# A change to a kernel

A Trainium2 kernel in Tile. Each change is traced through the code before it is run; then its result is given, and at the end why.

## The inputs

From the reference program:

~~~python
D_MODEL = 1024
BATCH = 1
SEQ = 1024
DEPTH = 1
A_GROUPS = 4
A_GROUP_DIM = 128
A_WIDTH = A_GROUPS * A_GROUP_DIM
A_CHUNK = 128
DN_HEADS = 4
DN_HEAD_DIM = 128
DN_WIDTH = DN_HEADS * DN_HEAD_DIM
DN_CONV = 5
DN_CHUNK = 64
MLA_HEADS = 4
MLA_Q_RANK = 384
MLA_KV_RANK = 256
MLA_NOPE = 128
MLA_ROPE = 64
MLA_V = 128
MLA_WIDTH = MLA_HEADS * MLA_V
ROPE_THETA = 10000.0
Q_BLOCK = 128
MAX_POS_OFFSET = 4096
N_BRANCH = 3
BRANCH_WIDTH = 512
D_FF = 2816
FFN_CONV = 3
RMS_EPS = 1e-6
LN_EPS = 1e-5
IN_SIZES = (2 * A_WIDTH, 3 * DN_WIDTH, DN_WIDTH, 2 * DN_HEADS, 2 * DN_HEADS,
            MLA_Q_RANK, MLA_KV_RANK, MLA_ROPE, N_BRANCH * D_MODEL)
N_IN = 2 * A_WIDTH + 3 * DN_WIDTH + DN_WIDTH + 4 * DN_HEADS + MLA_Q_RANK + MLA_KV_RANK + MLA_ROPE + N_BRANCH * D_MODEL
kernel_name = "hybrid_gmlp_deltanet_mla_encoder"
_first_inputs = setup_inputs
_narrow_inputs = setup_inputs
~~~

The reference program's inputs, by name, type and shape:

~~~text
x: float32 [1, 1024, 1024]
c: float32 [1, 1024]
positions: int32 [1, 1024]
w_ada: float32 [1, 1024, 6144]
b_ada: float32 [1, 6144]
norm_w: float32 [1, 4, 1024]
w_in: float32 [1, 1024, 6864]
b_gate: float32 [1, 3, 1024]
a_ln_w: float32 [1, 512]
a_ln_b: float32 [1, 512]
a_w_sp: float32 [1, 4, 128, 128]
a_b_sp: float32 [1, 4, 128]
dn_conv_w: float32 [1, 5, 1536]
dn_a_log: float32 [1, 2, 4]
dn_dt_bias: float32 [1, 2, 4]
dn_o_norm_w: float32 [1, 128]
mla_q_norm_w: float32 [1, 384]
mla_kv_norm_w: float32 [1, 256]
mla_w_uq: float32 [1, 384, 768]
mla_w_ukv: float32 [1, 256, 1024]
w_branch: float32 [1, 3, 512, 1024]
w_o: float32 [1, 1024, 1024]
ffn_w_up: float32 [1, 1024, 5632]
ffn_conv_w: float32 [1, 3, 5632]
ffn_conv_b: float32 [1, 5632]
ffn_w_down: float32 [1, 2816, 1024]
~~~

## The kernel

This version passes the check below. Parts that the changes do not touch are left out, as marked.

~~~python
import math
from contextlib import ExitStack
from itertools import chain
import numpy as np
import concourse.bass as bass
import concourse.tile as tile
from concourse import mybir
from concourse.masks import make_identity
F32 = mybir.dt.float32
F32R = mybir.dt.float32r
F16 = mybir.dt.float16
I32 = mybir.dt.int32
# ... lines 13 to 15 left out
PSUM = bass.MemoryType.PSUM
DRAM = bass.MemoryType.DRAM
P = 128
D = 1024
S = 1024
KT = D // P
NH = 4
DFF = 2816
# ... lines 24 to 26 left out
def prep(inp):
# ... lines 28 to 44 left out
    cols = [g * P for g in range(4)]
# ... lines 46 to 85 left out
class InOrder:
    def __init__(self, tc, eng):
        self.tc, self.eng, self.last = tc, eng, None
    def __getattr__(self, name):
        def call(*args, **kw):
            ins = getattr(self.eng, name)(*args, **kw)
            if self.last is not None:
                info = mybir.DependencyInfo(mybir.DependencyClass.NoSync, mybir.DependencyReason.DATA)
                self.tc.add_manual_dep(ins.ins, self.last, info, reason="order")
# ... lines 95 to 97 left out
class Tensor:
    def __init__(self, nc, tc):
        self.nc, self.tc, self.kept, self.last, self.t = nc, tc, False, None, 0.0
    def queue(self, ins, moving, passes):
        if self.kept and self.last is not None:
            info = mybir.DependencyInfo(mybir.DependencyClass.NoSync, mybir.DependencyReason.DATA)
            self.tc.add_manual_dep(ins.ins, self.last, info, reason="order")
# ... lines 105 to 107 left out
    def matmul(self, out, w, x, **kw):
        self.queue(self.nc.tensor.matmul(out, w, x, **kw), x, 4 if x.dtype == F32 else 1)
    def transpose(self, out, x, ident):
        self.queue(self.nc.tensor.transpose(out, x, ident), ident, 2)
def build(nc, tc, I, out, dbg=None, stop=None):
    V, A, G, SY = nc.vector, nc.scalar, nc.gpsimd, nc.sync
    T = Tensor(nc, tc)
    main = ExitStack()
    def pool(es, name, bufs=1, side="left", space=None):
        kw = dict(name=name, bufs=bufs)
        if space is not None:
            kw["space"] = space
        else:
            kw["side"] = side
        if space != DRAM:
            kw["reuse_waits"] = "tile"
        return es.enter_context(tc.tile_pool(**kw))
# ... lines 125 to 128 left out
    dram = pool(main, "dram", space=DRAM)
    def ctile(name, shape, dt=F32, src=None):
# ... lines 131 to 134 left out
    def r32(t):
        return t.bitcast(F32)
    def split(hi, lo, src, eng=None, keep=False):
        ins = A.copy(hi, src)
        if keep:
            tc.keep_in_program_order(ins)
        (eng or V).tensor_tensor(lo, src, r32(hi), op=ALU.subtract)
    def mm3(ps, wh, wl, xh, xl, start, stop):
        T.matmul(ps, wh, xh, start=start, stop=False)
        T.matmul(ps, wh, xl, start=False, stop=False)
        T.matmul(ps, wl, xh, start=False, stop=stop)
    ident = ctile("ident", [P, P])
# ... lines 147 to 162 left out
    psE = ExitStack()
    ps_mm = pool(psE, "ps_mm0", 8, space=PSUM)
# ... lines 165 to 173 left out
    def w_split(pl, src, shape, tag, bufs=2, rawbufs=2, parts=1, keep=False, raw=None):
        if raw is None:
            raw = pl.tile(shape, F32, tag=tag + "r", name=tag + "r", bufs=rawbufs)
# ... lines 177 to 185 left out
    with ExitStack() as es:
        xp = pool(es, "sx", side="right")
        tp = pool(es, "s0", side="right")
# ... lines 189 to 191 left out
        T.kept = True
# ... lines 193 to 195 left out
        junk = tp.tile([P, D], F32, tag="hf", name="junk", bufs=2)
        xs = []
        for t in range(KT):
            xs.append(xp.tile([P, D], F32, tag="x", name="x", bufs=6))
# ... lines 200 to 212 left out
            pt = ps_mm.tile([P, 512], F32, tag="mm", name="cb")
# ... lines 214 to 229 left out
            pts = [ps_mm.tile([P, 512], F32, tag="mm", name="xT") for _ in range(2)]
# ... lines 231 to 239 left out
        def nl_mm(t, k, ps, w, n):
            tk = slice(t * P, (t + 1) * P)
            wh, wl = [m[:, min(k, m.shape[1] - 1), :] for m in w]
# ... lines 243 to 249 left out
        def nl_tile():
            return ps_mm.tile([P, 512], F32, tag="mm", name="nl")
        nls = [nl_tile() for _ in range(KT)]
        mods = tp.tile([P, 2 * KT], F32, tag="mods", name="mods")
        raws, wn0 = [], []
        def wn_hi(k):
            raws.append(tp.tile([P, 480], F32, tag="wnr", name="wnr", bufs=2))
            SY.dma_start(raws[k], I["w_nl"][k])
            wn0.append([tp.tile([P, 1, 480], F32R, tag=f"wn{m}", name=f"wn{m}", bufs=3) for m in "hl"])
# ... lines 259 to 274 left out
            f = tp.tile([P, S], F32, tag="hf", name="hf", bufs=2)
# ... lines 276 to 285 left out
        T.kept = False
    def proj_t(f, evac):
        for _ in proj_steps(load_t(f), evac):
# ... lines 289 to 291 left out
    def proj_steps(w, evac):
        wh, wl = w
        for hf in range(2):
            ps = ps_mm.tile([P, 512], F32, tag="mm", name="pj")
# ... lines 296 to 313 left out
    def stile(name, shape, src=None):
# ... lines 315 to 323 left out
    lnb, gg = stile("lnb", [P, 8, 8]), stile("gg", [P, 8, 8])
# ... lines 325 to 328 left out
    A.activation(az, az, AF.Exp, scale=-1.0)
    tc.keep_in_program_order(A.activation(al_b, al_b, AF.Exp))
    A.activation(az, az, AF.Ln, bias=one1)
    V.scalar_tensor_tensor(az, zz, 0.0, az, op0=ALU.max, op1=ALU.add)
# ... lines 333 to 335 left out
    pt = ps_mm.tile([P, 512], F32, tag="mm", name="gps")
# ... lines 337 to 341 left out
    V.tensor_tensor(GLb, Gc, lnb, op=ALU.add)
# ... lines 343 to 348 left out
    psE = ExitStack()
    ps_mm = pool(psE, "ps_mm", 2, space=PSUM)
# ... lines 351 to 354 left out
    def ctile2(name, shape, dt=F32, src=None):
# ... lines 356 to 369 left out
    def dtile(tag, shape, dt=F32, bufs=1):
        return dp.tile(shape, dt, tag=tag, name=tag, bufs=bufs)
# ... lines 372 to 374 left out
    def conv_silu(h, which):
        w = dn_conv[:, h, which, :]
        raw = []
# ... lines 378 to 454 left out
            at = dtile("at", [P, 4, P], bufs=4)
# ... lines 456 to 573 left out
        V.tensor_scalar(ssq, ssq, RMS_EPS, None, op0=ALU.add)
# ... lines 575 to 585 left out
        V.tensor_tensor(o2, oss, oss, op=ALU.mult)
        V.tensor_tensor(so, so, o2, op=ALU.mult)
        V.tensor_scalar(so, so, 1.0 / (P * P), RMS_EPS, op0=ALU.mult, op1=ALU.add)
        G.tensor_tensor(so, so, mhalf[:, 0:8], op=ALU.pow)
        V.tensor_tensor(so, so, oss, op=ALU.mult)
        V.tensor_scalar(so, so, float(P) ** -0.5, None, op0=ALU.mult)
        for eng, n in ((V, 0), (G, 4)):
# ... lines 593 to 596 left out
        for hf in range(2):
# ... lines 598 to 610 left out
        def squares(src, n, keep=None):
# ... lines 612 to 631 left out
        for nm in ("Gp", "nGp", "rowL", "negr", "kds"):
# ... lines 633 to 652 left out
        for hf in range(2):
# ... lines 654 to 664 left out
        for hf in range(2):
# ... lines 666 to 678 left out
        for hf in range(2):
# ... lines 680 to 691 left out
    T.kept = True
# ... lines 693 to 699 left out
    for _ in fill:
        pass
    T.kept = False
# ... lines 703 to 713 left out
    gt2w = late.tile([P, D], F32, tag="gt2w", name="gt2w")
# ... lines 715 to 727 left out
    ADAB = 4
# ... lines 729 to 768 left out
    with ExitStack() as es:
        tp = pool(es, "sa", side="right")
# ... lines 771 to 782 left out
        for c in range(2):
            raw = vN[:, :, c * 256 : c * 256 + 256]
# ... lines 785 to 789 left out
        for c in range(2):
            for t in range(KT):
                ps = ps_mm.tile([P, 512], F32, tag="mm", name="av")
                tk = slice(t * P, (t + 1) * P)
                for k in range(KT):
                    wh, wl = wv[2 * c + k // 4]
# ... lines 796 to 826 left out
        for _ in range(8):
            next(zg[0], None)
        for g in range(4):
            u = us[g]
            for m in "hl":
                (oah if m == "h" else oal).append(ab.tile([P, S], F32R, tag=f"oa{m}{g}", name=f"oa{m}{g}"))
            if g % 2 == 0:
                ada_step()
            for hf in range(2):
# ... lines 836 to 841 left out
                sl = slice(hf * 512, hf * 512 + 512)
                V.tensor_tensor(mf, mf, u[:, sl], op=ALU.mult)
                split(oah[g][:, sl], oal[g][:, sl], mf)
                for _ in range(3):
                    if next(zg[0], 0) == 0:
                        next(zg[1], None)
        for z in zg:
            for _ in z:
                pass
    obp = pool(abE, "obp", side="right")
    obh = [obp.tile([P, S], F32R, tag=f"obh{k}", name=f"obh{k}") for k in range(4)]
    obl = [obp.tile([P, S], F32R, tag=f"obl{k}", name=f"obl{k}") for k in range(4)]
    xp = pool(abE, "xc", side="right")
    xc = []
    ssq = xp.tile([P, KT, 2], F32, tag="ssq", name="ssq")
    def c_norm(t, pl, jpl):
        x = pl.tile([P, 640], F32, tag="xc", name="xc", bufs=2)
        SY.dma_start(x, nl_d[t * P : (t + 1) * P, 16:656])
        junk = jpl.tile([P, 512], F32, tag="adaw", name="cj", bufs=ADAB if jpl is adp else 1)
        A.activation(junk[:, 0:384], x[:, 0:384], AF.Square, accum_out=ssq[:, t, 0:1])
        A.activation(junk[:, 0:256], x[:, 384:640], AF.Square, accum_out=ssq[:, t, 1:2])
        V.tensor_scalar(ssq[:, t, 0:1], ssq[:, t, 0:1], 1.0 / 384, RMS_EPS, op0=ALU.mult, op1=ALU.add)
        V.tensor_scalar(ssq[:, t, 1:2], ssq[:, t, 1:2], 1.0 / 256, RMS_EPS, op0=ALU.mult, op1=ALU.add)
        G.tensor_tensor(ssq[:, t, :], ssq[:, t, :], mhalf[:, 0:2], op=ALU.pow)
        V.tensor_scalar(x[:, 0:384], x[:, 0:384], ssq[:, t, 0:1], None, op0=ALU.mult)
        V.tensor_scalar(x[:, 384:640], x[:, 384:640], ssq[:, t, 1:2], None, op0=ALU.mult)
        xc.append(x)
    if True:
        for h in range(NH):
            z = (*zs, u0, zs[0])[h]
            if h >= 2:
# ... lines 873 to 875 left out
                for _ in z_steps(zs[1], h, z):
# ... lines 877 to 879 left out
            split(obh[h], obl[h], z)
            dump("obf", z, lambda x: x[h])
            dump("oaf", r32(oah[h]), lambda x: x[h])
    for _ in ada_it:
        pass
    inE.close()
    psE.close()
    pre = [w_split(wbp, I["w_br"][n, 0], [P, 4, P], "wb") for n in range(2)]
    psE = ExitStack()
    ps_mm = pool(psE, "ps_mm2", 6, space=PSUM)
    ps_dn = pool(psE, "ps_dn2", 2, space=PSUM)
    acc_d = dram.tile([KT, P, S], F32, tag="acc_d", name="acc_d")
    x1_d = dram.tile([S, D], F32, tag="x1_d", name="x1_d")
    peE = ExitStack()
# ... lines 894 to 900 stand in the diff
    clo = [cp.tile([P, S], F32R, tag=f"clo{k}", name=f"clo{k}") for k in range(5)]
    scE = ExitStack()
    tp = pool(scE, "sc")
    cs = tp.tile([P, 2, KT, 32], F32, tag="cs", name="cs")
    cw = tp.tile([P, 5], F32, tag="cw", name="cw")
    def rope(o1, o2, x1, x2, co, si, shape, tag, nb):
        ta = tp.tile(shape, F32, tag=tag + "a", name=tag + "a", bufs=nb)
        tb = tp.tile(shape, F32, tag=tag + "b", name=tag + "b", bufs=nb)
        V.tensor_tensor(o1, x1, co, op=ALU.mult)
        V.tensor_tensor(ta, x2, si, op=ALU.mult)
        V.tensor_tensor(o2, x2, co, op=ALU.mult)
        V.tensor_tensor(tb, x1, si, op=ALU.mult)
        G.tensor_tensor(o1, o1, ta, op=ALU.subtract)
        G.tensor_tensor(o2, o2, tb, op=ALU.add)
    def c_tab():
# ... lines 916 to 931 left out
        V.tensor_scalar(kn, kn, MAGIC, None, op0=ALU.add)
        V.tensor_scalar(kn, kn, MAGIC, None, op0=ALU.subtract)
        rest = 2 * math.pi
        for bits in (5, 10, 20, None):
            cc = rest if bits is None else math.floor(rest * 2**bits) / 2**bits
            rest -= cc
            V.scalar_tensor_tensor(cs, kn, -cc, cs, op0=ALU.mult, op1=ALU.add)
        V.tensor_scalar(cs[:, 0], cs[:, 0], math.pi / 2, None, op0=ALU.add)
        PIF = 3.1415925
        V.tensor_scalar(cs, cs, PIF, -PIF, op0=ALU.min, op1=ALU.max)
        A.activation(cs, cs, AF.Sin)
        cos, sin = cs[:, 0], cs[:, 1]
# ... lines 944 to 953 stand in the diff
            pb = ps_dn.tile([P, 512], F32, tag="dn", name="kpB")
# ... lines 955 to 963 stand in the diff
        cos, sin = cs[:, 0], cs[:, 1]
        for t in (2, 3):
            c_norm(t, tp, tp)
        wh, wl = w_split(tp, I["w_qp"], [P, 3, 256], "wqp", bufs=1, rawbufs=1, keep=True)
        yield LATC[2], None
        todo = []
        def to_head(n2, tk):
            pt = ps_dn.tile([P, 512], F32, tag="dn", name="qpT")
            for h in range(NH):
                T.transpose(pt[:, h * P : (h + 1) * P], r32(n2)[:, h].rearrange("p a c -> p (a c)"), ident)
            A.copy(qp[:, :, tk], pt.rearrange("p (h c) -> p h c", h=NH))
        for half in range(2):
            sl = slice(half * 512, half * 512 + 512)
            for k in range(5):
                pt = ps_dn.tile([P, 512], F32, tag="dn", name="cT")
                for j in range(4):
                    T.transpose(pt[:, j * P : (j + 1) * P], xc[half * 4 + j][:, k * P : (k + 1) * P], ident)
                A.activation(chi[k][:, sl], pt, AF.Copy, scale=cw[:, k : k + 1])
                V.scalar_tensor_tensor(clo[k][:, sl], pt, cw[:, k : k + 1], r32(chi[k])[:, sl], op0=ALU.mult, op1=ALU.subtract)
                yield LATC[4], None
            if half == 0:
                for t in range(4, KT):
                    c_norm(t, tp if t > 5 else xp, tp)
            for t in range(half * 4, half * 4 + 4):
                ps = ps_mm.tile([P, 512], F32, tag="mm", name="qpe")
                tk = slice(t * P, (t + 1) * P)
                for k in range(3):
                    mm3(ps[:, 0:256], chi[k][:, tk], clo[k][:, tk], wh[:, k, :], wl[:, k, :], k == 0, k == 2)
# ... lines 992 to 997 left out
                A.copy(n2[:, :, 0, :], rq)
                V.tensor_tensor(n2[:, :, 1, :], rq, r32(n2)[:, :, 0, :], op=ALU.subtract)
                todo.append((n2, tk))
                yield LATC[5], None
                if len(todo) > 1:
                    to_head(*todo.pop(0))
            yield LATC[3] if half == 0 else LATC[8], None
# ... lines 1005 to 1007 left out
    def load_up(pl, n, k, gb=3, wpl=None, raw=None):
        w = w_split(wpl or wbp, I["w_br"][n, k], [P, 4, P], "wb", raw=raw)
        return w, load_gate(pl, n, k, gb)
    def load_gate(pl, n, k, gb=3):
        g = pl.tile([P, S], F32, tag="g", name="g", bufs=gb)
# ... lines 1013 to 1015 left out
    def up_half(w, ps, xh, xl, hf):
        wh, wl = w
        for kt in range(4):
            for wt, x in ((wh, xh), (wh, xl), (wl, xh)):
                T.matmul(ps, wt[:, kt, :], x[kt][:, hf * 512 : hf * 512 + 512],
                         start=(kt == 0 and wt is wh and x is xh), stop=(kt == 3 and wt is wl))
                yield
    def up_steps(w, g, xh, xl):
        wh, wl = w
        pss = [ps_mm.tile([P, 512], F32, tag="mm", name="up") for _ in range(2)]
        for kt in range(4):
            for wt, x in ((wh, xh), (wh, xl), (wl, xh)):
                for hf in range(2):
                    T.matmul(pss[hf], wt[:, kt, :], x[kt][:, hf * 512 : hf * 512 + 512],
                             start=(kt == 0 and wt is wh and x is xh), stop=(kt == 3 and wt is wl))
# ... lines 1031 to 1033 left out
        for _ in it:
            pass
    def up_end(g, pss):
        for hf in range(2):
# ... lines 1038 to 1044 left out
        held = None
# ... lines 1046 to 1056 left out
    T.kept = True
# ... lines 1058 to 1062 left out
    for _ in fill:
        pass
    T.kept = False
    scE.close()
    suE.close()
    abE.close()
    wbE.close()
    kvE = ExitStack()
    kv = pool(kvE, "kv", side="right")
    def kvtile(nm):
        return kv.tile([P, S], F32R, tag="kv", name=nm, bufs=16)
    qoE = ExitStack()
    qo = pool(qoE, "qo", side="right")
    def qtile(nm):
        return qo.tile([P, S], F32R, tag="qo", name=nm, bufs=10)
    qnT, knT, vv = [], [], []
    with ExitStack() as es:
        tp = pool(es, "sh")
        def projc(src, kts, oh, ol, tag):
            wh, wl = w_split(tp, src, [P, len(kts), P], tag, bufs=1, rawbufs=1)
            for hf in range(2):
                sl = slice(hf * 512, hf * 512 + 512)
                ps = ps_mm.tile([P, 512], F32, tag="mm", name="pc")
                for n, k in enumerate(kts):
                    mm3(ps, wh[:, n, :], wl[:, n, :], chi[k][:, sl], clo[k][:, sl], n == 0, n == len(kts) - 1)
                split(oh[:, sl], ol[:, sl], ps)
        for h in range(NH):
            q2 = (qtile("qnh"), qtile("qnl"))
            projc(I["w_qn"][h], (0, 1, 2), q2[0], q2[1], "wqn")
            qnT.append(q2)
            k2 = (kvtile("knh"), kvtile("knl"))
            projc(I["w_kn"][h], (3, 4), k2[0], k2[1], "wkn")
            knT.append(k2)
            if h % 2 == 0:
                v2 = [[kvtile("vv").rearrange("p (t c) -> p t c", t=4) for _ in range(2)] for _ in range(2)]
                wh, wl = w_split(tp, I["w_v"][h // 2], [P, 2, 256], "wvv", bufs=1, rawbufs=1)
                for t in range(KT):
                    ps = ps_mm.tile([P, 512], F32, tag="mm", name="vv")
                    tk = slice(t * P, (t + 1) * P)
                    for n in range(2):
                        mm3(ps[:, 0:256], chi[3 + n][:, tk], clo[3 + n][:, tk], wh[:, n, :], wl[:, n, :], n == 0, n == 1)
                    split(v2[0][t // 4][:, t % 4, :], v2[1][t // 4][:, t % 4, :], ps[:, 0:256])
                vv.append(v2)
    cE.close()
    psE.close()
    psE = ExitStack()
    ps_s = pool(psE, "ps_s", 2, space=PSUM)
    ps_t = pool(psE, "ps_t", 2, space=PSUM)
    ps_o = pool(psE, "ps_o", 2, space=PSUM)
    och, ocl = [], []
    scale = 192.0 ** -0.5
    mpE = ExitStack()
    wbc = pool(mpE, "wbc", side="right")
    sm = pool(mpE, "sm", side="right")
    first = []
    with ExitStack() as es:
        tp = pool(es, "sat")
        def scores(u, pns):
            h, qb = u // 8, u % 8
            tk = slice(qb * P, (qb + 1) * P)
            ps = ps_s.tile([P, S], F32, tag="s", name="s")
            for hf in range(2):
                sl = slice(hf * 512, hf * 512 + 512)
                o = ps[:, sl]
                T.matmul(o, qnT[h][0][:, tk], knT[h][0][:, sl], start=True, stop=False)
# ... lines 1128 to 1134 stand in the diff
            V.tensor_scalar(mx[:, 0:1], mx[:, 0:1], -scale, None, op0=ALU.mult)
            pn = tp.tile([P, S], F32, tag="pn", name="pn", bufs=4)
            A.activation(pn, ps, AF.Exp, bias=mx[:, 0:1], scale=scale, accum_out=mx[:, 1:2])
            V.reciprocal(mx[:, 1:2], mx[:, 1:2])
            V.tensor_scalar(pn, pn, mx[:, 1:2], None, op0=ALU.mult)
            pns.append(pn)
        def av_steps(u, pth, ptl):
            h, sl = u // 8, slice((u % 8) * P, (u % 8) * P + 256)
            vh, vl = vv[h // 2]
            vs = slice((h % 2) * P, (h % 2) * P + P)
            po = ps_o.tile([P, 512], F32, tag="o", name="po")
            for kt in range(KT):
                mm3(po[:, 0:256], vh[kt // 4][:, kt % 4, vs], vl[kt // 4][:, kt % 4, vs], pth[:, kt, :], ptl[:, kt, :], kt == 0, kt == KT - 1)
                if kt % 3 == 2:
                    yield
            split(och[h][:, sl], ocl[h][:, sl], po[:, 0:256])
        NU = NH * 8
        nxt, av = [], iter(())
        T.kept = True
        for u in range(2):
            drain(scores(u, nxt))
        for u in range(0, NU, 2):
            if u % 8 == 0:
                och.append(qtile("och"))
                ocl.append(qtile("ocl"))
# ... lines 1160 to 1166 left out
            for b in range(2):
                for hf in range(2):
                    next(fill, None)
                    pt = ps_t.tile([P, 512], F32, tag="t", name="pT")
                    for j in range(4):
                        T.transpose(pt[:, j * P : (j + 1) * P], cur[b][:, (hf * 4 + j) * P : (hf * 4 + j + 1) * P], ident)
                    os_ = (slice(None), slice(hf * 4, hf * 4 + 4), slice(b * P, b * P + P))
                    p4 = pt.rearrange("p (j c) -> p j c", j=4)
                    A.copy(pth[os_], p4)
                    V.tensor_tensor(ptl[os_], p4, r32(pth)[os_], op=ALU.subtract)
# ... lines 1177 to 1179 left out
        for k in range(2):
            raw = kv.tile([P, D], F32, tag="wor", name="wbr")[:, 0:512].rearrange("p (k c) -> p k c", k=4)
            w, g = load_up(sm, 2, k, 2, wbc, raw)
            first.append((w, g, ps_s.tile([P, S], F32, tag="s", name="upc")))
        halves = [[up_half(w, ps[:, hf * 512 : hf * 512 + 512], och, ocl, hf) for w, g, ps in first] for hf in range(2)]
        for it in (halves[0][0], av, halves[0][1], *halves[1]):
            drain(it)
        T.kept = False
        first = [(g, [ps[:, 0:512], ps[:, 512:S]]) for w, g, ps in first]
        for g, pss in first:
            up_end(g, pss)
    peE.close()
    psE.close()
    psE = ExitStack()
    ps_mm = pool(psE, "ps_mm3", 6, space=PSUM)
    ps_dn = pool(psE, "ps_dn3", 2, space=PSUM)
    bigE = ExitStack()
    big = pool(bigE, "big")
    def big_tile(nm):
        return big.tile([P, 4, 512], F32R, tag="big", name=nm, bufs=8)
    def btiles(nm):
        ts = [[big_tile(nm) for _ in range(2)] for _ in range(2)]
        return [[ts[m][k // 4][:, k % 4, :] for k in range(KT)] for m in range(2)]
    mg = [btiles("mg"), btiles("mg")]
    wo = [None] * KT
    def load_wo(k):
        wo[k] = [kvtile("wo") for _ in range(2)]
        raw = kv.tile([P, D], F32, tag="wor", name="wor")
        SY.dma_start(raw, I["w_o"][k])
        split(wo[k][0], wo[k][1], raw)
    for k in range(5):
        load_wo(k)
    acE = ExitStack()
    ap = pool(acE, "ac", side="right")
    acs = [qo.tile([P, S], F32, tag="qo", name="ac", bufs=10) for _ in range(2)]
    gs = [first[0][0], first[1][0], ap.tile([P, S], F32, tag="g2", name="g")]
    def load_c(k):
        g = gs[k % 3]
        SY.dma_start(g, gt_d[2 * KT + k])
        w = w_split(wbc, I["w_br"][2, k], [P, 4, P], "wb", raw=ap.tile([P, 4, P], F32, tag="wbr", name="wbr", bufs=2))
# ... lines 1220 to 1223 left out
    ahead = [load_c(2)]
    for k in range(KT):
        ac = acs[k % 2]
        if k < 2:
            g = first[k][0]
        else:
            if k < KT - 1:
                ahead.append(load_c(k + 1))
            w, g = ahead.pop(0)
# ... lines 1233 to 1235 left out
        if k < KT - 1:
            G.tensor_tensor(g, g, ac, op=ALU.add)
        for hf in range(2):
            if k == KT - 1:
                sl = slice(hf * 512, hf * 512 + 512)
                V.tensor_tensor(g[:, sl], g[:, sl], ac[:, sl], op=ALU.add)
            split(mg[hf][0][k], mg[hf][1][k], g[:, hf * 512 : hf * 512 + 512])
        if k + 2 < KT:
            SY.dma_start(ac, acc_d[k + 2])
        dump("mgf", g, lambda x: x[k])
    acE.close()
    mpE.close()
# ... lines 1248 to 1286 stand in the diff
    def h2_tile(t, pts):
        hf_, c_ = t // 4, slice((t % 4) * P, (t % 4) * P + P)
        for n, pt in enumerate(pts):
            for j in range(4):
                k = n * 4 + j
                T.transpose(pt[:, j * P : (j + 1) * P], x1[t][:, k * P : (k + 1) * P], ident)
            for j in range(4):
                k = n * 4 + j
                o, i_ = F[hf_][:, k, c_], pt[:, j * P : (j + 1) * P]
                if n == 0:
                    A.activation(o, i_, AF.Identity, bias=sh2[:, k : k + 1], scale=sm2[:, k : k + 1])
# ... lines 1298 to 1345 stand in the diff
                if t == 4:
                    for nm in ("B11", "B21"):
                        x_op(nm)
                    for u in range(4):
# ... lines 1350 to 1490 stand in the diff
            c["x"] = dw.tile([P, D], F32, tag="xr", name="x1r", bufs=3)
            SY.dma_start(c["x"], x1_d[tk, :])
# ... lines 1493 to 1506 stand in the diff
                A.dma_start(out[tk, sl], xt[:, sl])
        if (gr, t) != (1, 3):
# ... lines 1509 to 1520 stand in the diff
            for ts in ((0, 1), (2, 3)):
                for f in range(3):
# ... lines 1523 to 1529 stand in the diff
                for hf in range(2):
                    down_mm(gr, f, t, hf)
            get(1)
        for t in range(4):
            c = {}
            for hf in range(2):
# ... lines 1536 to 1545 stand in the diff
    main.close()
def kernel(**inputs):
    import concourse.bacc as bacc
    from concourse.bass_utils import run_bass_kernel_spmd
    arrays = prep(inputs)
    nc = bacc.Bacc("TRN2", target_bir_lowering=False, num_devices=1, dynamic_dma_scratch_size=2048)
    aps = {k: nc.dram_tensor(k, a.shape, mybir.dt.from_np(a.dtype), kind="ExternalInput").ap() for k, a in arrays.items()}
    out = nc.dram_tensor("out", (S, D), F32, kind="ExternalOutput").ap()
# ... lines 1554 to 1556 left out
    return r.results[0]["out"].reshape(1, S, D)
~~~

## The check

Each version is built for the chip and then run in the instruction-level simulator with its race detector on. The run must end, and the outputs must be finite and agree with the reference within bounds. A version can fail by a data race, a semaphore race, a deadlock, NaN or inf, wrong values, a read of memory that it has not written, or a refusal by the build. The simulator fills memory that was never written with NaN and refuses most reads of bytes that still belong to an earlier tile. Tile gives a tile its slot at its first write; tiles of one tag take their slots in the order in which the code first writes them, while other ready work may be reordered; a deadlock over slots is found when the kernel is built. The race detector takes semaphore waits and drains, with what follows from them, as order. Queue order serves between TensorE's matmuls and transposes, except in the row-tile case below; on another engine it does not order a compute instruction's write after an earlier compute instruction's read, whatever the distance. It also counts as data races, when nothing orders them, two engines on one PSUM bank and 32-partition quadrant, reads included; two matmuls from different row tiles of one tiling mode into one bank and quadrant; and two Pool instructions in which different Q7 cores both read or both write the same 16 partitions, the cores being counted from each operand's start partition. A wait on an engine's compute instruction covers its earlier compute instructions. Most reads of SBUF or PSUM bytes last written under another tensor's name are refused, padding included.

## Change 1, to the kernel above

~~~diff
--- before.py
+++ after.py
@@ -894,7 +894,7 @@
     pe = pool(peE, "pe")
     qp = pe.tile([P, NH, S], F32R, tag="qp", name="qp")
     kpa = pe.tile([P, S], F32R, tag="kpa", name="kpa")
-    kpb = pe.tile([64, S], F32R, tag="kpb", name="kpb")
+    kpb = pe.tile([P, S], F32R, tag="kpb", name="kpb")
     cE = ExitStack()
     cp = pool(cE, "cp")
     chi = [cp.tile([P, S], F32R, tag=f"chi{k}", name=f"chi{k}") for k in range(5)]
@@ -944,10 +944,11 @@
         rk = tp.tile([P, KT, 64], F32, tag="rk", name="rk")
         rope(rk[:, :, 0:32], rk[:, :, 32:64], kr[:, :, 0:32], kr[:, :, 32:64], cos, sin, [P, KT, 32], "rk", 1)
         kn2 = tp.tile([P, KT, 2, 64], F32R, tag="kn2", name="kn2")
-        kl2 = tp.tile([P, KT, 64], F32R, tag="kl2", name="kl2")
+        kl2 = tp.tile([P, KT, 2, 64], F32R, tag="kl2", name="kl2")
         A.copy(kn2[:, :, 0, :], rk)
         A.copy(kn2[:, :, 1, :], rk)
-        V.tensor_tensor(kl2, rk, r32(kn2)[:, :, 0, :], op=ALU.subtract)
+        for n in range(2):
+            V.tensor_tensor(kl2[:, :, n, :], rk, r32(kn2)[:, :, 0, :], op=ALU.subtract)
         yield LATC[0], None
         for hf in range(2):
             pa = ps_dn.tile([P, 512], F32, tag="dn", name="kpA")
@@ -955,9 +956,9 @@
             for j in range(4):
                 t = hf * 4 + j
                 T.transpose(pa[:, j * P : (j + 1) * P], r32(kn2)[:, t].rearrange("p a c -> p (a c)"), ident)
-                T.transpose(pb[0:64, j * P : (j + 1) * P], r32(kl2)[:, t, :], ident)
+                T.transpose(pb[:, j * P : (j + 1) * P], r32(kl2)[:, t].rearrange("p a c -> p (a c)"), ident)
             A.copy(kpa[:, hf * 512 : hf * 512 + 512], pa)
-            A.copy(kpb[:, hf * 512 : hf * 512 + 512], pb[0:64, :])
+            A.copy(kpb[:, hf * 512 : hf * 512 + 512], pb)
             yield LATC[1], None
         done["CK"] = T.t
     def c_prep():
@@ -1128,7 +1129,7 @@
                 T.matmul(o, qnT[h][0][:, tk], knT[h][1][:, sl], start=False, stop=False)
                 T.matmul(o, qnT[h][1][:, tk], knT[h][0][:, sl], start=False, stop=False)
                 T.matmul(o, qp[:, h, tk], kpa[:, sl], start=False, stop=False)
-                T.matmul(o, qp[0:64, h, tk], kpb[:, sl], start=False, stop=True)
+                T.matmul(o, qp[:, h, tk], kpb[:, sl], start=False, stop=True)
                 yield
             mx = tp.tile([P, 2], F32, tag="mx", name="mx", bufs=4)
             V.tensor_reduce(mx[:, 0:1], ps, axis=AX.X, op=ALU.max)
@@ -1248,39 +1249,42 @@
     qoE.close()
     NF = DFF // P
     g_d = dram.tile([NF, P, S], F32, tag="g_d", name="g_d")
+    NF = DFF // P
+    g_d = dram.tile([NF, P, S], F32, tag="g_d", name="g_d")
     wuE = ExitStack()
     wup = pool(wuE, "wup")
     fE = ExitStack()
+    x1b = pool(fE, "x1b")
     fp = pool(fE, "fp")
     x1E = ExitStack()
     x1p = pool(x1E, "x1p", side="right")
     tp = pool(x1E, "so", side="right")
-    x1 = [None] * KT
+    x1, xts, wo_ps = [None] * KT, [None] * KT, [None] * KT
     F = [fp.tile([P, KT, 512], F32, tag=f"F{hf}", name=f"F{hf}") for hf in range(2)]
-    def wo_tile(t):
-        tk = slice(t * P, (t + 1) * P)
+    def wo_mm(t):
         hf_, c_ = t // 4, slice((t % 4) * P, (t % 4) * P + P)
-        xt = tp.tile([P, D], F32, tag="xt", name="xt", bufs=2)
-        SY.dma_start(xt, I["x"][tk, :])
-        x1[t] = x1p.tile([P, D], F32, tag="x1", name="x1", bufs=2)
-        pss = [ps_mm.tile([P, 512], F32, tag="mm", name="y") for _ in range(2)]
+        xts[t] = tp.tile([P, D], F32, tag="xt", name="xt")
+        SY.dma_start(xts[t], I["x"][t * P : (t + 1) * P, :])
+        wo_ps[t] = [ps_mm.tile([P, 512], F32, tag="mm", name="y") for _ in range(2)]
         for hf in range(2):
             sl = slice(hf * 512, hf * 512 + 512)
             for k in range(KT):
-                mm3(pss[hf], mg[hf_][0][k][:, c_], mg[hf_][1][k][:, c_], wo[k][0][:, sl], wo[k][1][:, sl], k == 0, k == KT - 1)
-        junk = x1[t]
+                mm3(wo_ps[t][hf], mg[hf_][0][k][:, c_], mg[hf_][1][k][:, c_], wo[k][0][:, sl], wo[k][1][:, sl], k == 0, k == KT - 1)
+    def wo_norm(t):
+        xt, pss = xts[t], wo_ps[t]
+        x1[t] = (x1b if t % 2 else x1p).tile([P, D], F32, tag="x1", name="x1")
         s2 = tp.tile([P, 4], F32, tag="s2", name="s2", bufs=4)
-        for hf in range(2):
-            A.activation(junk[:, hf * 512 : hf * 512 + 512], pss[hf], AF.Square, accum_out=s2[:, hf : hf + 1])
+        halves = [slice(hf * 512, hf * 512 + 512) for hf in range(2)]
+        for hf, sl in enumerate(halves):
+            A.activation(x1[t][:, sl], pss[hf], AF.Square, accum_out=s2[:, hf : hf + 1])
         V.tensor_tensor(s2[:, 0:1], s2[:, 0:1], s2[:, 1:2], op=ALU.add)
         V.tensor_scalar(s2[:, 0:1], s2[:, 0:1], 1.0 / D, RMS_EPS, op0=ALU.mult, op1=ALU.add)
         G.tensor_tensor(s2[:, 0:1], s2[:, 0:1], mhalf[:, 0:1], op=ALU.pow)
-        for hf in range(2):
-            sl = slice(hf * 512, hf * 512 + 512)
+        for hf, sl in enumerate(halves):
             V.scalar_tensor_tensor(x1[t][:, sl], pss[hf], s2[:, 0:1], gt1w[:, sl], op0=ALU.mult, op1=ALU.mult)
         V.tensor_tensor(xt, x1[t], xt, op=ALU.add)
-        G.dma_start(x1_d[tk, :], xt)
-        A.activation(junk, xt, AF.Square, accum_out=s2[:, 2:3])
+        G.dma_start(x1_d[t * P : (t + 1) * P, :], xt)
+        A.activation(x1[t], xt, AF.Square, accum_out=s2[:, 2:3])
         V.tensor_scalar(s2[:, 2:3], s2[:, 2:3], 1.0 / D, RMS_EPS, op0=ALU.mult, op1=ALU.add)
         G.tensor_tensor(s2[:, 2:3], s2[:, 2:3], mhalf[:, 0:1], op=ALU.pow)
         V.tensor_scalar(x1[t], xt, s2[:, 2:3], None, op0=ALU.mult)
@@ -1298,48 +1302,77 @@
                 else:
                     V.tensor_scalar(o, i_, sm2[:, k : k + 1], sh2[:, k : k + 1], op0=ALU.mult, op1=ALU.add)
     X = {}
-    def x_op(nm, pl=None, tag=None):
-        X[nm] = [(pl.tile([P, 4, 512], F32R, tag=f"{tag}{m}", name=f"{nm}{m}") if pl else big_tile(f"{nm}{m}")) for m in "hl"]
+    def x_op(nm, pl=None):
+        X[nm] = [(pl.tile([P, 4, 512], F32R, tag=f"{nm}{m}", name=f"{nm}{m}") if pl else big_tile(f"{nm}{m}")) for m in "hl"]
     def x_split(nm, cols, src, eng=None):
         split(X[nm][0][:, :, cols], X[nm][1][:, :, cols], src, eng)
-    raws = {}
+    raws, W = {}, {}
     def up_load(p):
+        if p >= NF:
+            return
         r = []
         for f in (p, NF + p):
-            r.append(wup.tile([P, KT, P], F32, tag="wur", name="wur", bufs=3))
+            r.append(wup.tile([P, KT, P], F32, tag="wur", name="wur", bufs=4))
             SY.dma_start(r[-1], I["w_up"][f])
         raws[p] = r
         o = [wup.tile([P, KT, P], F32R, tag="wu1", name=f"wu1{m}", bufs=4) for m in "hl"]
         split(o[0], o[1], r[0])
-        return {"A11": [x[:, 0:4, :] for x in o], "A12": [x[:, 4:8, :] for x in o]}
-    def up_sums(p, w):
+        W[p] = {"A11": [x[:, 0:4, :] for x in o], "A12": [x[:, 4:8, :] for x in o]}
+    def sums_32(p):
+        if p >= NF:
+            return
+        r1, r2 = raws[p]
+        s32 = wus.tile([P, KT, P], F32, tag="s32", name="s32")
+        p3, p2 = s32[:, 0:4, :], s32[:, 4:8, :]
+        V.tensor_tensor(p3, r1[:, 0:4, :], r2[:, 0:4, :], op=ALU.add)
+        V.tensor_tensor(p2, p3, r2[:, 4:8, :], op=ALU.add)
+        o = [wus.tile([P, KT, P], F32R, tag="wu32", name=f"wu32{m}", bufs=4) for m in "hl"]
+        split(o[0], o[1], s32)
+        W[p]["P3"], W[p]["P2"] = ([x[:, n * 4 : n * 4 + 4, :] for x in o] for n in range(2))
+        W[p]["p2"] = p2
+    def sums_14(p):
+        if p >= NF:
+            return
         r1, r2 = raws.pop(p)
-        a11, a12, a21, a22 = r1[:, 0:4, :], r1[:, 4:8, :], r2[:, 0:4, :], r2[:, 4:8, :]
-        pl = sp = wus
-        s32 = sp.tile([P, KT, P], F32, tag="s32", name="s32")
-        s14 = sp.tile([P, KT, P], F32, tag="s14", name="s14")
-        p3, p2, p1, p4 = s32[:, 0:4, :], s32[:, 4:8, :], s14[:, 0:4, :], s14[:, 4:8, :]
-        V.tensor_tensor(p3, a11, a21, op=ALU.add)
-        G.tensor_tensor(p1, a21, a22, op=ALU.add)
-        V.tensor_tensor(p2, a11, p1, op=ALU.add)
-        G.tensor_tensor(p4, a12, p2, op=ALU.add)
-        o = {}
-        for nm, src, shape, eng in (("32", s32, [P, KT, P], V), ("14", s14, [P, KT, P], G), ("22", a22, [P, 4, P], V)):
-            o[nm] = [pl.tile(shape, F32R, tag="wu" + nm, name=f"wu{nm}{m}", bufs=4 if nm != "14" else 2) for m in "hl"]
-            split(o[nm][0], o[nm][1], src, eng)
-        w["P3"], w["P2"] = ([x[:, n * 4 : n * 4 + 4, :] for x in o["32"]] for n in range(2))
-        w["P1"], w["P4"] = ([x[:, n * 4 : n * 4 + 4, :] for x in o["14"]] for n in range(2))
-        w["A22"] = o["22"]
-    def prod(ps, w, x, start):
+        s14 = wuq.tile([P, KT, P], F32, tag="s14", name="s14")
+        G.tensor_tensor(s14[:, 0:4, :], r2[:, 0:4, :], r2[:, 4:8, :], op=ALU.add)
+        G.tensor_tensor(s14[:, 4:8, :], r1[:, 4:8, :], W[p].pop("p2"), op=ALU.add)
+        a22 = [wus.tile([P, 4, P], F32R, tag="wu22", name=f"wu22{m}", bufs=4) for m in "hl"]
+        split(a22[0], a22[1], r2[:, 4:8, :])
+        W[p]["A22"] = a22
+        o = [wuq.tile([P, KT, P], F32R, tag="wu14", name=f"wu14{m}", bufs=2) for m in "hl"]
+        for n, nm in enumerate(("P1", "P4")):
+            sl = slice(n * 4, n * 4 + 4)
+            split(o[0][:, sl, :], o[1][:, sl, :], s14[:, sl, :], G)
+            W[p][nm] = [x[:, sl, :] for x in o]
+    def prod(ps, w, x, start, cols=slice(0, 512)):
         for k in range(4):
-            wh, wl, xh, xl = w[0][:, k, :], w[1][:, k, :], x[0][:, k, :], x[1][:, k, :]
-            T.matmul(ps, wh, xh, start=start and k == 0, stop=False, skip_group_check=True)
-            T.matmul(ps, wh, xl, start=False, stop=False, skip_group_check=True)
-            T.matmul(ps, wl, xh, start=False, stop=k == 3, skip_group_check=True)
+            wh, wl, xh, xl = w[0][:, k, :], w[1][:, k, :], x[0][:, k, cols], x[1][:, k, cols]
+            T.matmul(ps[:, cols], wh, xh, start=start and k == 0, stop=False, skip_group_check=True)
+            T.matmul(ps[:, cols], wh, xl, start=False, stop=False, skip_group_check=True)
+            T.matmul(ps[:, cols], wl, xh, start=False, stop=k == 3, skip_group_check=True)
+    def t_ops(cols):
+        f11, f21, f12, f22 = F[0][:, 0:4, cols], F[0][:, 4:8, cols], F[1][:, 0:4, cols], F[1][:, 4:8, cols]
+        V.tensor_tensor(f11, f11, f12, op=ALU.subtract)
+        V.tensor_tensor(f12, f22, f12, op=ALU.subtract)
+        yield
+        x_split("T3", cols, f12)
+        yield
+        V.scalar_tensor_tensor(f12, f11, -1.0, f22, op0=ALU.mult, op1=ALU.subtract)
+        x_split("T2", cols, f12)
+        yield
+        x_split("T1", cols, f11, G)
+        yield
+        V.scalar_tensor_tensor(f21, f12, -1.0, f21, op0=ALU.mult, op1=ALU.subtract)
+        x_split("T4", cols, f21)
+        yield
+        x_split("B22", cols, f22, G)
+        yield
     T.kept = True
-    W = {}
     for t in range(KT):
-        wo_tile(t)
+        wo_mm(t)
+        if t < KT - 1:
+            wo_norm(t)
         if t > 0:
             h2_tile(t - 1, [ps_dn.tile([P, 512], F32, tag="dn", name="x1T") for _ in range(2)])
             if t <= 4:
@@ -1350,141 +1383,187 @@
                         for n, nm in enumerate(("B11", "B21")):
                             x_split(nm, slice(u * P, u * P + P), F[0][:, n * 4 : n * 4 + 4, u * P : u * P + P], G if n else V)
         if t == 5:
-            W = {p: up_load(p) for p in range(2)}
+            for p in range(2):
+                up_load(p)
+    ta, tb = t_ops(slice(0, 384)), t_ops(slice(384, 512))
+    next(ta)
+    wo_norm(KT - 1)
     psE.close()
     psE = ExitStack()
     ps_u = pool(psE, "ps_u", space=PSUM)
     uA = [ps_u.tile([P, S], F32, tag=f"uA{n}", name="uA") for n in range(2)]
     uB = [ps_u.tile([P, S], F32, tag=f"uB{n}", name="uB") for n in range(2)]
     half = (slice(0, 512), slice(512, S))
-    def first(p):
+    m7s = {}
+    parts = (slice(0, 384), slice(384, 512))
+    def m1(p):
+        if p >= NF:
+            return
         a, b = uA[p % 2][:, half[1]], uA[p % 2][:, half[0]]
         if p < 2:
             T.matmul(b, W[p]["A11"][0][:, 0, :], X["B11"][0][:, 0, :], start=True, stop=True, skip_group_check=True)
         prod(a, W[p]["A11"], X["B11"], True)
         A.copy(b, a)
-    def second(p):
+    def m2(p):
         prod(uA[p % 2][:, half[0]], W[p]["A12"], X["B21"], False)
-    first(0)
-    second(0)
-    first(1)
-    hxE = ExitStack()
-    def t_ops(cols, sums, n):
-        f11, f21, f12, f22 = F[0][:, 0:4, cols], F[0][:, 4:8, cols], F[1][:, 0:4, cols], F[1][:, 4:8, cols]
-        t3, t1, t2, t4 = (sums.tile([P, 4, n], F32, tag=f"t{k}", name=f"t{k}") for k in (3, 1, 2, 4))
-        V.tensor_tensor(t3, f22, f12, op=ALU.subtract)
-        x_split("T3", cols, t3)
-        V.tensor_tensor(t1, f11, f12, op=ALU.subtract)
-        V.scalar_tensor_tensor(t2, t1, -1.0, f22, op0=ALU.mult, op1=ALU.subtract)
-        x_split("T2", cols, t2)
-        x_split("T1", cols, t1, G)
-        V.scalar_tensor_tensor(t4, t2, -1.0, f21, op0=ALU.mult, op1=ALU.subtract)
-        x_split("T4", cols, t4)
-        x_split("B22", cols, f22, G)
-    h2_tile(KT - 1, [uB[0][:, half[0]], uB[0][:, half[1]]])
-    second(1)
+    def m7_part(p, cols):
+        prod(uB[p % 2][:, half[0]], W[p]["P3"], X["T3"], cols.start == 0, cols)
+    def m7_copy(p):
+        m7s[p] = tg.tile([P, 512], F32, tag="m7", name="m7", bufs=2)
+        A.copy(m7s[p], uB[p % 2][:, half[0]])
+    def m7(p):
+        if p < NF:
+            m7_part(p, slice(0, 512))
+            m7_copy(p)
+    def m6_part(p, cols):
+        prod(uA[p % 2][:, half[1]], W[p]["P2"], X["T2"], False, cols)
+    def e_add(p):
+        V.tensor_tensor(uB[p % 2][:, half[0]], uA[p % 2][:, half[1]], m7s[p], op=ALU.add)
+    def m6(p):
+        m6_part(p, slice(0, 512))
+        e_add(p)
+    def m5(p):
+        a, d = uA[p % 2][:, half[1]], uB[p % 2][:, half[1]]
+        prod(a, W[p]["P1"], X["T1"], False)
+        V.tensor_tensor(d, a, m7s.pop(p), op=ALU.add)
+    def m3(p):
+        prod(uB[p % 2][:, half[0]], W[p]["A22"], X["T4"], False)
+    def m4(p):
+        prod(uA[p % 2][:, half[1]], W[p]["P4"], X["B22"], False)
+        del W[p]
+    m1(0)
+    m2(0)
+    m1(1)
+    m2(1)
     x1E.close()
     kvE.close()
+    hxE = ExitStack()
     hx = pool(hxE, "hx", side="right")
-    tsE = ExitStack()
-    sums = pool(tsE, "sums", side="right")
     for nm in ("T3", "T2"):
         x_op(nm)
     for nm in ("T1", "T4", "B22"):
-        x_op(nm, hx, nm)
-    t_ops(slice(0, 384), sums, 384)
-    t_ops(slice(384, 512), sums, P)
-    tsE.close()
+        x_op(nm, hx)
+    wus = pool(hxE, "wus", side="right")
+    next(ta)
+    sums_32(0)
+    next(ta)
+    sums_32(1)
+    next(ta)
+    h2_tile(KT - 1, [uB[1][:, half[0]], uB[1][:, half[1]]])
+    for n in range(3):
+        next(tb)
+    for pt in parts[:1]:
+        for p in range(2):
+            m7_part(p, pt)
+        for p in range(2):
+            m6_part(p, pt)
+    next(tb)
+    next(ta)
+    next(tb)
+    next(ta)
+    next(tb)
     fE.close()
-    epE = ExitStack()
-    ep = pool(epE, "ep")
     ffE = ExitStack()
-    wus = pool(ffE, "wus", side="right")
     tg = pool(ffE, "sg")
     fcw = tg.tile([P, 44, 3], F32, tag="fcw", name="fcw")
     SY.dma_start(fcw, I["f_conv"])
     V.tensor_scalar(fcw[:, NF : 2 * NF, :], fcw[:, NF : 2 * NF, :], -1.0, None, op0=ALU.mult)
     fcb = tg.tile([P, 44], F32, tag="fcb", name="fcb")
     SY.dma_start(fcb, I["f_cb"])
-    m7s = {}
-    def third(p):
-        e = uB[p % 2][:, half[0]]
-        prod(e, W[p]["P3"], X["T3"], True)
-        m7s[p] = tg.tile([P, 512], F32, tag="m7", name="m7", bufs=2)
-        A.copy(m7s[p], e)
-    def fourth(p):
-        a, e = uA[p % 2][:, half[1]], uB[p % 2][:, half[0]]
-        prod(a, W[p]["P2"], X["T2"], False)
-        V.tensor_tensor(e, a, m7s[p], op=ALU.add)
-    def fifth(p):
-        a, d = uA[p % 2][:, half[1]], uB[p % 2][:, half[1]]
-        prod(a, W[p]["P1"], X["T1"], False)
-        V.tensor_tensor(d, a, m7s.pop(p), op=ALU.add)
-    def last_two(p):
-        prod(uB[p % 2][:, half[0]], W[p]["A22"], X["T4"], False)
-        prod(uA[p % 2][:, half[1]], W[p]["P4"], X["B22"], False)
-        del W[p]
+    wuq = pool(ffE, "wuq")
     def conv(f, ps):
         o = tg.tile([P, S], F32, tag="cv", name="cv", bufs=3)
         A.activation(o, ps, AF.Identity, bias=fcb[:, f : f + 1], scale=fcw[:, f, 1:2])
         V.scalar_tensor_tensor(o[:, 1:S], ps[:, 0 : S - 1], fcw[:, f, 0:1], o[:, 1:S], op0=ALU.mult, op1=ALU.add)
         V.scalar_tensor_tensor(o[:, 0 : S - 1], ps[:, 1:S], fcw[:, f, 2:3], o[:, 0 : S - 1], op0=ALU.mult, op1=ALU.add)
         return o
+    cb = {}
+    def second_row(p):
+        cb[p] = conv(NF + p, uB[p % 2])
     def gated(p):
         a = conv(p, uA[p % 2])
         A.activation(a, a, AF.Silu)
-        b = conv(NF + p, uB[p % 2])
-        V.tensor_tensor(a, a, b, op=ALU.mult)
+        V.tensor_tensor(a, a, cb.pop(p), op=ALU.mult)
         A.dma_start(g_d[p], a)
-    def prep(p):
-        if p < NF:
-            if p not in W:
-                W[p] = up_load(p)
-            up_sums(p, W[p])
     for p in range(2):
-        prep(p)
-    third(0)
-    fourth(0)
-    third(1)
-    fifth(0)
-    last_two(0)
+        m7_part(p, parts[1])
+        m7_copy(p)
+    sums_14(0)
+    for p in range(2):
+        m6_part(p, parts[1])
+        e_add(p)
+    m5(0)
+    sums_14(1)
+    m5(1)
+    m3(0)
+    second_row(0)
+    m4(0)
     gated(0)
-    prep(2)
-    fourth(1)
-    fifth(1)
-    last_two(1)
+    up_load(2)
+    sums_32(2)
+    m3(1)
+    second_row(1)
+    m7(2)
+    sums_14(2)
+    m4(1)
     gated(1)
-    prep(3)
+    m1(2)
+    up_load(3)
+    sums_32(3)
     for p in range(2, NF):
-        first(p)
-        third(p)
-        fourth(p)
-        second(p)
-        fifth(p)
-        last_two(p)
+        m6(p)
+        m7(p + 1)
+        m2(p)
+        m5(p)
+        m1(p + 1)
+        m3(p)
+        second_row(p)
+        m4(p)
+        sums_14(p + 1)
         gated(p)
-        prep(p + 2)
+        up_load(p + 2)
+        sums_32(p + 2)
+    steps = {}
+    def down_raw(gr, f, graw):
+        raw = wup.tile([P, D], F32, tag="wur", name="wdr", bufs=4)
+        SY.dma_start(raw, I["w_dn"][f])
+        SY.dma_start(graw, g_d[f][:, gr * 512 : gr * 512 + 512])
+        return raw
+    def early_steps(n):
+        for f in range(n):
+            graw = tg.tile([P, 512], F32, tag="m7", name="gr", bufs=2)
+            raw = down_raw(0, f, graw)
+            w = big_tile("wd")
+            wd = [w[:, m * 2 : m * 2 + 2, :].rearrange("p a c -> p (a c)") for m in range(2)]
+            if f % 2 == 0:
+                g = big_tile("gg")
+            gg_ = [g[:, (f % 2) * 2 + m, :] for m in range(2)]
+            split(gg_[0], gg_[1], graw, G)
+            split(wd[0], wd[1], raw)
+            steps[0, f] = wd, gg_
+    EARLY = 5
+    early_steps(EARLY)
     ffE.close()
     hxE.close()
+    psE.close()
+    psE = ExitStack()
+    ps_y = pool(psE, "ps_y", space=PSUM)
+    banks = [ps_y.tile([P, 512], F32, tag=f"y{n}", name="y") for n in range(8)]
+    ys = [[banks[n], banks[n + 1]] for n in (0, 4, 6, 2)]
     dnE = ExitStack()
     dw = pool(dnE, "dw", side="right")
-    ys = [uA[0], uB[0], uA[1], uB[1]]
-    steps = {}
     def down_step(gr, f):
-        raw = wup.tile([P, D], F32, tag="wur", name="wdr", bufs=3)
-        SY.dma_start(raw, I["w_dn"][f])
         graw = dw.tile([P, 512], F32, tag="gr", name="gr", bufs=4)
-        SY.dma_start(graw, g_d[f][:, gr * 512 : gr * 512 + 512])
-        pl, n = (ep, 1) if (gr, f) == (0, 0) else (dw, 6)
-        wd = [pl.tile([P, D], F32R, tag=f"wd{m}", name=f"wd{m}", bufs=n) for m in "hl"]
-        gg_ = [pl.tile([P, 512], F32R, tag=f"g{m}", name=f"g{m}", bufs=n) for m in "hl"]
+        raw = down_raw(gr, f, graw)
+        wd = [dw.tile([P, D], F32R, tag=f"wd{m}", name=f"wd{m}", bufs=6) for m in "hl"]
+        gg_ = [dw.tile([P, 512], F32R, tag=f"g{m}", name=f"g{m}", bufs=6) for m in "hl"]
         split(gg_[0], gg_[1], graw)
         split(wd[0], wd[1], raw, G if f % 3 == 2 else V)
         steps[gr, f] = wd, gg_
     def down_mm(gr, f, t, hf):
         wd, g = steps[gr, f]
         tk = slice(t * P, (t + 1) * P)
-        mm3(ys[t][:, half[hf]], g[0][:, tk], g[1][:, tk], wd[0][:, half[hf]], wd[1][:, half[hf]], f == 0, f == NF - 1)
+        mm3(ys[t][hf], g[0][:, tk], g[1][:, tk], wd[0][:, half[hf]], wd[1][:, half[hf]], f == 0, f == NF - 1)
     def finish(gr, t, hf, c):
         tk = slice((gr * 4 + t) * P, (gr * 4 + t + 1) * P)
         if hf == 0:
@@ -1493,14 +1572,14 @@
             c["o"] = dw.tile([P, D], F32, tag="yo", name="yo", bufs=3)
             c["s"] = dw.tile([P, 2], F32, tag="s3", name="s3", bufs=4)
         xt, o, s2 = c["x"], c["o"], c["s"]
-        A.activation(o[:, half[hf]], ys[t][:, half[hf]], AF.Square, accum_out=s2[:, hf : hf + 1])
+        A.activation(o[:, half[hf]], ys[t][hf], AF.Square, accum_out=s2[:, hf : hf + 1])
         if hf == 0:
             return
         V.tensor_tensor(s2[:, 0:1], s2[:, 0:1], s2[:, 1:2], op=ALU.add)
         V.tensor_scalar(s2[:, 0:1], s2[:, 0:1], 1.0 / D, RMS_EPS, op0=ALU.mult, op1=ALU.add)
         G.tensor_tensor(s2[:, 0:1], s2[:, 0:1], mhalf[:, 0:1], op=ALU.pow)
-        for sl in half:
-            V.scalar_tensor_tensor(o[:, sl], ys[t][:, sl], s2[:, 0:1], gt2w[:, sl], op0=ALU.mult, op1=ALU.mult)
+        for n, sl in enumerate(half):
+            V.scalar_tensor_tensor(o[:, sl], ys[t][n], s2[:, 0:1], gt2w[:, sl], op0=ALU.mult, op1=ALU.mult)
         for sl in half:
             V.tensor_tensor(xt[:, sl], xt[:, sl], o[:, sl], op=ALU.add)
             if (gr, t) == (1, 3):
@@ -1509,12 +1588,11 @@
             A.dma_start(out[tk, :], xt)
     LAST = NF - 4
     order = [(gr, f) for gr in range(2) for f in range(NF)]
-    ahead = iter(order)
+    ahead = iter(order[EARLY:])
     def get(n):
         for _ in range(n):
             if (o := next(ahead, None)) is not None:
                 down_step(*o)
-    get(5)
     for gr in range(2):
         f0 = 0
         if gr == 0:
@@ -1523,7 +1601,8 @@
                     for t in ts:
                         for hf in range(2):
                             down_mm(gr, f, t, hf)
-            get(3)
+                    if ts[0] == 0:
+                        get(1)
             f0 = 3
         for f in range(f0, LAST):
             for t in range(4):
@@ -1536,10 +1615,10 @@
                 for f in range(LAST, NF):
                     down_mm(gr, f, t, hf)
                 finish(gr, t, hf, c)
-        get(4 if gr == 0 else 0)
+            if gr == 0:
+                get(1)
     T.kept = False
     dnE.close()
-    epE.close()
     wuE.close()
     bigE.close()
     psE.close()
~~~

### Trace

1. Hunks in order.
 - `kpb` grows from 64 to 128 partitions.
 - `kl2` is doubled, and the transposes into `pb` and the copies out of it become full width.
 - The fifth score matmul uses all of `qp[:, h, tk]`.
 - `NF` and `g_d` are stated twice. `wo_tile` splits into `wo_mm` and `wo_norm`; tag `x1` goes to one slot each in `x1b` and `x1p`, and `xt` to one slot.
 - `wur` goes to 4 slots. `up_sums` splits into `sums_32` (pool `wus`: `s32`, and `wu32` with 4 slots) and `sums_14` (pool `wuq`: `s14`, and `wu14` with 2 slots). `prod` gains `cols`.
 - `t_ops` becomes a generator working in place in `F`. The product schedule is reordered, with column parts 0:384 and 384:512 for p = 0 and 1.
 - `early_steps` puts five down steps in tags `big` and `m7`. PSUM tiles `y0` to `y7` replace reuse of `uA`/`uB`. The `get` calls move.

2. `kpb`. `qp` holds the high part of q in rows 0:64 and the low part in rows 64:128, and `kpa` holds k-high twice. With k-low in both halves of `kpb`, the fifth matmul adds q-low times k-low, a tiny correct term. `kl2[:, t]` flattens to 128 columns, so its transpose fills `pb[:, 128 columns]` and the copy reads only written bytes. Sound.

3. `g_d` twice under one DRAM tag. The first handle is never written in the printed lines. Every `g_d[p]` write and `g_d[f]` read uses the second handle.

4. `x1` and `xt`. At t = 2, `wo_norm(2)` writes the `x1p` slot last read by `h2_tile(0)`, emitted at t = 1. At t = 7, `x1[7]` follows `x1[5]` in `x1b`, read by `h2_tile(5)`, emitted at t = 6. `xt` of t follows `wo_norm(t-1)`. `x1[7]` sits in `x1b`, inside `fE`, so `x1E.close()` before `h2_tile(KT - 1, ...)` does not strand it.

5. Space near the peak, per partition.
 - Old phase: `big` 65536, `wup` 12288+16384, `fp` 32768, `kv` 65536+4096, `x1` 8192, `xt` 8192 = 212992, plus `s2` and constants.
 - New same phase: 65536+32768+4096+32768+69632+4096+4096 = 212992, plus the same `s2`.
 - New `hx` phase: 65536+32768+36864+49152 (`hx`)+28672 (`wus`) = 212992, without `s2`.
 None exceeds what already fitted.

6. `t_ops` order. Each generator yields six times. `ta` is advanced 1+3+2 times and `tb` 3+3, so both complete. T3 is split from `f12` before T2 overwrites it; B11 and B21 were split at t = 4, before `f11` and `f21` change. Columns 0:384 of `F[1]` come from tiles 4, 5 and 6, all transposed before the first `next(ta)`.

7. Written bits for the column parts. `m7_part(p, parts[0])` has `start` true at k = 0. The Trainium skill's page on PSUM says this clears the bits of the whole 2 KiB bank in the written quadrants, while only addressed columns are set again. So `m7_part(p, parts[1])` with `start` false overwrites columns 384:512 first and then accumulates. Does `h2_tile(KT - 1)` in `uB[1]` spoil this? It comes before the start matmul, so no.

8. Slots of `wur` and `wu1`. `up_load(0)` and `up_load(1)` take four of four `wur`; `up_load(2)` follows `sums_14(0)` and `sums_14(1)`. `wu1` has two per p: at p = 10, `up_load(12)` follows `m2(10)` and only 11 stays live. Four suffice.

9. `s32` has one slot. `sums_32(1)` waits for `sums_14(0)`, which reads `W[0]["p2"]` and is emitted much later. Is there a cycle? `sums_14(0)` needs `s14` in `wuq`, laid over the former `x1b`/`F` bytes. The last users of those bytes are `t_ops` and `h2_tile(KT - 1)`, whose TensorE part is ahead of `m7_part(1, parts[0])`. Nothing there needs `s32` of p = 1. Other ready work may move ahead, so this wait can be met, unless an unseen line holds VectorE in program order.

10. `wu14` has `bufs=2`, and each p takes both slots: `o = [wuq.tile([P, KT, P], F32R, tag="wu14", ..., bufs=2) for m in "hl"]`. Each tile carries P1 in `[:, 0:4]` and P4 in `[:, 4:8]`. The tiles of p are therefore released only after both `m5(p)` and `m4(p)`. The prologue reads:
 `m5(0)`, `sums_14(1)`, `m5(1)`, `m3(0)`, `second_row(0)`, `m4(0)`.
 - `sums_14(0)` occupies both slots.
 - `sums_14(1)` first-writes `wu14` h and needs a slot, so it waits for `m4(0)`, which reads `W[0]["P4"]`.
 - `m5(1)` reads `W[1]["P1"]`, hence waits for `sums_14(1)`.
 - `m4(0)` comes after `m5(1)` in the code.

11. May TensorE take `m4(0)` before `m5(1)`? `T.kept = True` is set before the `for t in range(KT)` loop and becomes False only after the down phase. `queue` then runs `self.tc.add_manual_dep(ins.ins, self.last, info, reason="order")` for every matmul, chaining each to the previous one. The lines updating `last` are left out; the printed call plainly means the previous TensorE instruction. So `m4(0)` needs `m5(1)`, `m5(1)` needs `sums_14(1)`, `sums_14(1)` needs the slot, and the slot needs `m4(0)`. The circle is closed, and reordering on GpSimd or ScalarE does not open it.

12. Could the slot count be satisfied otherwise? `wuq` is a single pool, `bufs=2` is explicit, and four tiles (two for p = 0, two for p = 1) must be live together. In the removed code the order was `fifth(0)`, `last_two(0)`, ..., `fifth(1)`: P4 of p = 0 was consumed before P1 of p = 1 was needed, so two slots sufficed.

13. Same tag elsewhere. `sums_14(2)` stands before `m4(1)`, but `m4(1)` does not need it, so it merely waits. In the loop at p = 10, `sums_14(11)` follows `m4(10)`. At p = 21, `sums_14(22)` returns. Only the prologue closes a circle.

14. Down phase. EARLY takes 5 `wd` and 3 `gg` tiles, 8 of 8 in `big`, after the X operands' last use. Gets in gr 0: three bring indices 5 to 7, fifteen bring 8 to 22, and four bring 23 to 26. Index 24 waits for a `wd` slot until the matmuls of f = 18, t = 3, which need nothing from it. `y0` to `y7` fill eight banks.

15. Weighing. Arithmetic, written bits, space and operands hold. The `wu14` circle is met on every schedule, because TensorE order is forced by dependency edges and the slot count is fixed. It would be found over slots when the kernel is built, before any value is computed. The forecast is deadlock.

Verdict before the run: it deadlocks (chance of passing: 4 in 100).

### Result

The version deadlocked.

~~~text
DeadlockException: Deadlock detected!
Tile wu14h_13376 (needed by I-13378, InstTensorCopy from kernel.py::138) is waiting for a slot of tag 'wu14' of pool 'wuq' (bufs=2); all of that tag's slots are held by wu14h_13324, wu14l_13325.
Tile s14_13475 (needed by I-13476, InstTensorTensor from kernel.py::1338) is waiting for a slot of tag 's14' (without tag= or offset=, a tile's tag is its name) of pool 'wuq' (bufs=1); all of that tag's slots are held by s14_13369.
Tile wu22h_13478 (needed by I-13480, InstTensorCopy from kernel.py::138) is waiting for a slot of tag 'wu22' of pool 'wus' (bufs=4); all of that tag's slots are held by wu22h_13320, wu22h_13372, wu22l_13321, wu22l_13373.
Tile wur_13648 (needed by I-13649, InstDMACopy from kernel.py::1316) is waiting for a slot of tag 'wur' (without tag= or offset=, a tile's tag is its name) of pool 'wup' (bufs=4); all of that tag's slots are held by wur_13430, wur_13432, wur_13520, wur_13522.
Tile s32_13528 (needed by I-13529, InstTensorTensor from kernel.py::1327) is waiting for a slot of tag 's32' (without tag= or offset=, a tile's tag is its name) of pool 'wus' (bufs=1); all of that tag's slots are held by s32_13438.
If the tiles on a line above must be live at the same time, raise bufs= for their tag or give some of them another tag.
  line 1633, in kernel: with tile.TileContext(nc) as tc:
~~~

## Trying a fix

Steps 10 and 11 found this: `wu14h_13376` is the high tile of `sums_14(1)`, and `wu14h_13324` and `wu14l_13325` are p = 0's pair, held for `m4(0)`. A repair must free P1's bytes after `m5(0)`; separate half-size tiles do so in the same space, keeping the new order.

~~~diff
--- before.py
+++ after.py
@@ -1341,9 +1341,9 @@
         split(a22[0], a22[1], r2[:, 4:8, :])
         W[p]["A22"] = a22
-        o = [wuq.tile([P, KT, P], F32R, tag="wu14", name=f"wu14{m}", bufs=2) for m in "hl"]
         for n, nm in enumerate(("P1", "P4")):
             sl = slice(n * 4, n * 4 + 4)
-            split(o[0][:, sl, :], o[1][:, sl, :], s14[:, sl, :], G)
-            W[p][nm] = [x[:, sl, :] for x in o]
+            o = [wuq.tile([P, 4, P], F32R, tag="wu14", name=f"wu14{m}", bufs=4) for m in "hl"]
+            split(o[0], o[1], s14[:, sl, :], G)
+            W[p][nm] = o
     def prod(ps, w, x, start, cols=slice(0, 512)):
         for k in range(4):
~~~

P1 of p = 1 takes the two slots freed by `m5(0)`, so `m5(1)` can run; P4 of p = 1 can then take the two slots freed by `m5(1)`, which does not depend on it. Four tiles of 2048 bytes per partition equal the former two of 4096. The waits on `s14`, `wu22`, `wur` and `s32` then clear in turn. What remains is a fault in the down phase or a race that the deadlock hid; the recount of slots there finds none. Chance of passing: 80 in 100.

The patched version passed the check.

The run confirms that giving P1 and P4 separate tiles clears the deadlock and that the later waits could be met; it was not run on a chip. The patch cures the fault. Product order, splits and tile space stay as the change had them, so it gives up no part of the change. The text before the patch says that a repair must free P1's bytes after `m5(0)`; that is one way and not the only one. Moving `sums_14(1)` and `m5(1)` below `m4(0)` is another place to mend, untested, at the price of the new order.

## Why change 1 failed

A tile's slot is free only after the last reader of any part of it, and under `T.kept = True` that reader cannot overtake an earlier TensorE instruction. The first half comes from the message's slot report, the second from `queue`. Before the change, the order `fifth(0)`, `last_two(0)`, then `fifth(1)` protected a tile that held both operands, although it had two slots then too.

On a chip. The build stops while the instructions are being ordered, so no program exists and nothing reaches a chip.

The trace in hindsight. The forecast was right. Step 10 decided it, with the TensorE chain of step 11.

Step 11 rested on left-out lines for the update of `self.last`; the deadlock agrees with that reading. Step 12 holds for tiles that carry both P1 and P4: the patched version passed with only P4 of p = 0 still live when P1 of p = 1 is written.

Step 9 left a doubt about an unseen VectorE order. The message bears on it: the holder `s32_13438` is numbered after `s14_13369` and is likely the tile of `sums_32(2)`, so the wait of `sums_32(1)` was met. The patched version leaves the lines of steps 2, 3 and 14 alone and passed, which supports those steps under the check.

To carry over. When a software pipeline over a forced TensorE order is rearranged, count for each tag the tiles live between first write and last reader. If the next trip's tile is read before the last reader of the current one, let `bufs` cover both trips, or give some of the tiles another tag, or divide the tile so that the part needed next is freed by its own last reader in time, or put the readers back in an order that frees the tile first.
